# A change to a kernel

A Trainium2 kernel in Tile. Each change is traced through the code before it is run; then its result is given, and at the end why.

## The inputs

From the reference program:

~~~python
D_MODEL = 2048
BATCH = 1
SEQ = 256
DEPTH = 2
DEC_BATCH = 1
DEC_SEQ = 64
PAST_LEN = 512
CHUNK = 64
N_EVEN = (DEPTH + 1) // 2
N_ODD = DEPTH // 2
MLA_HEADS = 8
Q_RANK = 512
KV_RANK = 512
NOPE_DIM = 128
ROPE_DIM = 64
V_DIM = 128
ROPE_THETA = 10000.0
MLA_SCALE = (NOPE_DIM + ROPE_DIM) ** -0.5
MLA_QBLK = 128
MASK_NEG = -1e30
POOL_WINDOWS = (2, 4, 8, 16)
POOL_GROUPS = len(POOL_WINDOWS)
POOL_WIDTH = D_MODEL - MLA_HEADS * V_DIM
POOL_GROUP_DIM = POOL_WIDTH // POOL_GROUPS
POOL_KEEP = max(POOL_WINDOWS) - 1
IN_EVEN = Q_RANK + KV_RANK + ROPE_DIM + POOL_WIDTH
C_HEADS = 16
HEAD_F = 128
HEAD_I = D_MODEL // C_HEADS
C_FDIM = C_HEADS * HEAD_F
C_IDIM = C_HEADS * HEAD_I
IN_ODD = 2 * C_FDIM + 2 * C_IDIM
HGRN_BLK = 32
F_MIN = 1e-30
D_FF = 5632
CONV_W = 3
EPS = 1e-6
kernel_name = "mla_pool_hgrn2_convffn_stream_step"
F32 = jnp.float32
~~~

The reference program's inputs, by name, type and shape:

~~~text
x_prompt: float32 [1, 256, 2048]
x_sample: float32 [1, 64, 2048]
cache_mla_latent: float32 [1, 1, 512, 512]
cache_mla_krope: float32 [1, 1, 512, 64]
state_pool: float32 [1, 1, 15, 1024]
state_hgrn: float32 [1, 1, 16, 128, 128]
state_ffn_conv: float32 [2, 1, 2, 11264]
g_mix: float32 [2, 2048]
g_ffn: float32 [2, 2048]
g_final: float32 [2048]
w_in_a: float32 [1, 2048, 2112]
g_qa: float32 [1, 512]
w_qb: float32 [1, 512, 1536]
g_kva: float32 [1, 512]
w_uk: float32 [1, 512, 8, 128]
w_uv: float32 [1, 512, 8, 128]
w_pool: float32 [1, 4, 256, 256]
pool_scale: float32 [1, 1024]
w_out_a: float32 [1, 2048, 2048]
w_in_c: float32 [1, 2048, 8192]
lb_param: float32 [1, 2048]
g_onorm: float32 [1, 128]
w_out_c: float32 [1, 2048, 2048]
w_up: float32 [2, 2048, 11264]
conv_w: float32 [2, 3, 11264]
conv_b: float32 [2, 11264]
w_down: float32 [2, 5632, 2048]
~~~

## The kernel

This version passes the check below. Parts that the changes do not touch are left out, as marked.

~~~python
import numpy as np
import concourse.bacc as bacc
import concourse.bass as bass
import concourse.tile as tile
from concourse import mybir
from concourse.bass_utils import run_bass_kernel_spmd
F32 = mybir.dt.float32
F32R = mybir.dt.float32r
U8 = mybir.dt.uint8
AF = mybir.ActivationFunctionType
ALU = mybir.AluOpType
AX = mybir.AxisListType
P = 128
D = 2048
KD = D // P
LP, LS = 256, 64
T = LP + LS
PAST = 512
NKEY = T + PAST
DFF = 5632
MFF = DFF // P
QF = 11
NQ = MFF // QF
HEADS = 8
RD = 64
SCALE = (128 + RD) ** -0.5
CHEADS = 16
EPS = 1e-6
F_MIN = 1e-30
MASKED = -1e30
WINDOWS = (2, 4, 8, 16)
KEEP = 15
SUB = 8
CH = 8
RAW = 4
AHEAD = 3
NTILES = 6160
V_MIX, V_FFN, V_FIN, V_QA, V_KVA, V_PS, V_LB, V_ON, V_CNT, NV = 0, 32, 64, 80, 84, 88, 96, 112, 113, 129
LEVELS = (2, 4, 8, 16, 32, 64)
STACKED = (8, 9)
class Trunk:
    def __init__(self, nc, tc, io):
        self.nc, self.tc, self.io = nc, tc, io
        self.order = []
        self.uid = 0
        self.pending = []
        self.bgs = []
        self.next_hi = self.next_lo = 0
    def name(self, s="t"):
        self.uid += 1
        return f"{s}{self.uid}"
    def psum(self):
        return self.ps.tile([P, 512], F32, tag="ps", name=self.name("ps"))
    def quad(self, dt=F32):
        return self.qp.tile([P, 4, T], dt, tag="q", name=self.name("q"))
    def tmp(self, tag, shape, dt=F32, bufs=2, pool=None):
        return (pool or self.tp).tile(shape, dt, tag=tag, bufs=bufs, name=self.name(tag))
    def load_chunk(self, c):
        if c * CH >= NTILES:
            return
        t = self.wp.tile([P, CH, P], F32, tag="raw", bufs=RAW, name=self.name("raw"))
        self.nc.sync.dma_start(t, self.io["w"][c].rearrange("p (t m) -> p t m", t=CH))
        self.raw[c] = t
    def warm(self, func):
        t = self.cp.tile([P, 1], F32, tag="warm", bufs=1, name=self.name("warm"))
        self.nc.scalar.activation(t, self.eps, func)
    def split_hi(self, s):
        per = CH // SUB
        c, o = s // per, (s % per) * SUB
        hi = self.wp.tile([P, SUB, P], F32R, tag="whi", bufs=AHEAD + 1, name=self.name("whi"))
        self.nc.scalar.copy(hi, self.raw[c][:, o:o + SUB])
        self.whl[s] = [hi, None]
    def split_lo(self, s):
        per = CH // SUB
        c, o = s // per, (s % per) * SUB
        lo = self.wp.tile([P, SUB, P], F32R, tag="wlo", bufs=AHEAD + 1, name=self.name("wlo"))
        self.nc.vector.tensor_tensor(lo, self.raw[c][:, o:o + SUB], self.whl[s][0].bitcast(F32), op=ALU.subtract)
        self.whl[s][1] = lo
        if s in STACKED:
            self.nc.scalar.copy(self.whl[s][0][:, :, RD:], lo[:, :, RD:])
        if o + SUB == CH:
            del self.raw[c]
            self.load_chunk(c + RAW)
    def split_ahead(self, hi, lo):
        last = NTILES // SUB - 1
        while self.next_hi <= min(hi, last):
            self.split_hi(self.next_hi)
            self.next_hi += 1
        while self.next_lo <= min(lo, last):
            self.split_lo(self.next_lo)
            self.next_lo += 1
    def next_w(self, key, k, m):
        n = len(self.order)
        self.order.append((key, k, m))
        s, i = divmod(n, SUB)
        if i == 0:
            self.whl.pop(s - 1, None)
            self.split_ahead(s + AHEAD, s + AHEAD - 1)
        if i == 5:
            self.split_ahead(-1, s + AHEAD)
        hi, lo = self.whl[s]
        self.wpos = hi, lo, i
        return hi[:, i], lo[:, i]
    def next_w2(self, key, k, m):
        self.next_w(key, k, m)
        self.next_w(key, k, m + 1)
        hi, lo, i = self.wpos
        assert i % 2 == 1
        return tuple(t[:, i - 1:i + 1].rearrange("p a m -> p (a m)") for t in (hi, lo))
    def later(self, tiles, fn):
        self.pending.append([tiles, fn])
    def flush(self):
        while self.pending:
            todo, self.pending = self.pending, []
            for _, fn in todo:
                fn()
    def tick(self):
        for e in self.pending:
            e[0] -= 1
        due = [e for e in self.pending if e[0] <= 0]
        if due:
            self.pending = [e for e in self.pending if e[0] > 0]
            for e in due:
                e[1]()
        for e in list(self.bgs):
            e[1] -= 1
            if e[1] <= 0:
                self.step_bg(e)
    def add_bg(self, gen, delay):
        self.bgs.append([gen, delay])
    def step_bg(self, e):
        try:
            e[1] = next(e[0])
        except StopIteration:
            self.bgs.remove(e)
    def drain_bg(self):
        while self.bgs:
            self.step_bg(self.bgs[0])
    def mm(self, acc, key, k, m, xs, first, last):
        wh, wl = self.next_w(key, k, m)
        xh, xl = xs
        t = self.nc.tensor
        t.matmul(acc, wh, xh, start=first, stop=False)
        t.matmul(acc, wh, xl, start=False, stop=False)
        t.matmul(acc, wl, xh, start=False, stop=last)
        self.tick()
    def gemm(self, key, ms, ks, xs, evac, first=1, rest=1, tail=0, on_k=None, before=None):
        groups = [ms[:first]]
        i = first
        while i < len(ms):
            groups.append(ms[i:i + rest])
            i += rest
        for gi, g in enumerate(groups):
            accs = [self.psum()[:, :T] for _ in g]
            if gi == 0 and tail:
                steps = [(j, k) for j in range(len(g)) for k in ks[:-tail]]
                steps += [(j, k) for j in range(len(g)) for k in ks[-tail:]]
            else:
                steps = [(j, k) for k in ks for j in range(len(g))]
            for j, k in steps:
                if gi == 0 and on_k is not None and j == 0:
                    on_k(k)
                self.mm(accs[j], key, k, g[j], xs(k), k == ks[0], k == ks[-1])
            if gi == 0 and before is not None:
                before()
            for j, m in enumerate(g):
                evac(m, accs[j])
    def split_scaled(self, hi, lo, src, g, wait=0):
        self.nc.scalar.activation(hi, src, AF.Copy, scale=g)
        self.soon(wait, lambda: self.nc.vector.scalar_tensor_tensor(
            lo, src, g, hi.bitcast(F32), op0=ALU.mult, op1=ALU.subtract))
    def split_plain(self, hi, lo, src, wait=0):
        self.nc.scalar.copy(hi, src)
        self.soon(wait, lambda: self.nc.vector.tensor_tensor(lo, src, hi.bitcast(F32), op=ALU.subtract))
    def soon(self, wait, fn):
        if wait:
            self.later(wait, fn)
        else:
            fn()
    def new_ssq(self):
        return self.cp.tile([P, T], F32, tag="ssq", bufs=2, name=self.name("ssq"))
    def add_sq(self, ssq, src, first, wait=0):
        nc = self.nc
        if first:
            nc.scalar.activation(ssq, src, AF.Square)
        else:
            sq = self.cp.tile([P, T], F32, tag="sq", bufs=2, name=self.name("sq"))
            nc.scalar.activation(sq, src, AF.Square)
            self.soon(wait, lambda: nc.vector.tensor_add(ssq, ssq, sq))
    def halves(self, src, tag, pool):
        hi, lo = (pool.tile([P, T], F32R, tag=t, bufs=b, name=self.name(t)) for t, b in tag)
        self.split_plain(hi, lo, src)
        return hi, lo
    def sums(self, p, mat, parts):
        for i, x in enumerate(parts):
            self.nc.tensor.matmul(p, mat, x, start=i == 0, stop=i == 1)
    def std(self, parts, n):
        p = self.psum()[:, :T]
        self.sums(p, self.ones_r, parts)
        std = self.cp.tile([P, T], F32, tag="std", bufs=1, name=self.name("std"))
        self.nc.scalar.activation(std, p, AF.Sqrt, bias=self.eps, scale=1.0 / n)
        return std
    def rstd(self, std, tag="rstd", bufs=2, pool=None):
        r = (pool or self.cp).tile([P, T], F32, tag=tag, bufs=bufs, name=self.name(tag))
        self.nc.vector.reciprocal(r, std)
        return r
    def vec(self, i):
        return self.vecs[:, i:i + 1]
    def xt(self, k):
        return self.x[k // 4][:, k % 4]
    def begin_norm(self, gbase):
        self.xh = [self.quad(F32R) for _ in range(4)]
        self.xl = [self.quad(F32R) for _ in range(4)]
        self.ssq = self.new_ssq()
        self.gbase = gbase
    def prep(self, k, wait=2):
        src = self.xt(k)
        self.split_scaled(self.xh[k // 4][:, k % 4], self.xl[k // 4][:, k % 4], src, self.vec(self.gbase + k), wait)
        self.add_sq(self.ssq, src, k == 0, wait)
    def ssq_parts(self, ssq):
        return self.halves(ssq, (("sq", 2), ("sq", 2)), self.cp)
    def end_norm(self):
        parts = self.ssq_parts(self.ssq)
        def end():
            std = self.std(parts, D)
            self.later(3, lambda: setattr(self, "r", self.rstd(std)))
        self.later(4, end)
    def spread(self, held, evac, start, step):
        for i, (m, acc) in enumerate(held):
            self.later(start + step * i, lambda m=m, acc=acc: evac(m, acc))
    def xs(self, k):
        return self.xh[k // 4][:, k % 4], self.xl[k // 4][:, k % 4]
    def add_x(self, m, acc):
        self.nc.vector.tensor_add(self.xt(m), acc, self.xt(m))
    def run(self):
        nc, tc, io = self.nc, self.tc, self.io
        with (
            tc.tile_pool(name="cp", bufs=1) as self.cp,
            tc.tile_pool(name="wp", bufs=1) as self.wp,
            tc.tile_pool(name="qp", bufs=20) as self.qp,
            tc.tile_pool(name="ps", bufs=8, space=bass.MemoryType.PSUM) as self.ps,
        ):
            cp = self.cp
            self.eps = cp.tile([P, 1], F32, name="eps")
            nc.gpsimd.memset(self.eps, EPS)
            self.warm(AF.Sqrt)
            self.vecs = cp.tile([P, NV], F32, name="vecs")
            self.x = [self.quad() for _ in range(4)]
            self.raw, self.whl = {}, {}
            nc.gpsimd.dma_start(self.vecs, io["vecs"])
            self.first = []
            for i in range(2):
                t = self.wp.tile([P, CH, P], F32, tag="raw", bufs=RAW, name=self.name("raw"))
                src = io["w"][0].rearrange("p (t m) -> p t m", t=CH)
                nc.sync.dma_start(t[:, :CH // 2], src[:, i * CH // 2:(i + 1) * CH // 2])
                self.first.append(t)
                nc.sync.dma_start(self.x[0][:, i], io["x"][0, :, i])
            for k in range(2, 4):
                nc.sync.dma_start(self.x[0][:, k], io["x"][0, :, k])
            self.load_chunk(1)
            nc.sync.dma_start(self.x[1], io["x"][1])
            self.load_chunk(2)
            self.mats = cp.tile([P, 5, P], F32, name="mats")
            self.ones, self.ident, self.perm, self.fold, self.fold_perm = (self.mats[:, i] for i in range(5))
            self.layer0()
            self.ffn(0, V_MIX + KD)
            self.layer1()
            self.ffn(1, None)
            self.final()
        assert len(self.order) == NTILES, len(self.order)
    def layer0(self):
        nc, tc, io = self.nc, self.tc, self.io
        with tc.tile_pool(name="l0", bufs=1) as self.tp:
            tp = self.tp
            self.latT = tp.tile([P, 4, NKEY], F32, name="latT")
            self.kpe = tp.tile([P, NKEY], F32, name="kpe")
            self.latn = tp.tile([P, 5, 512], F32, name="latn")
            self.rope = tp.tile([P, 2, T], F32, name="rope")
            self.misc = (
                (self.latT[:, :, T:], io["latT"]),
                (self.kpe[:, T:], io["kpe"]),
                (self.latn[LS:, 0], io["latn"][LS:, 0]), (self.latn[:, 1:], io["latn"][:, 1:]),
            )
            with tc.tile_pool(name="l0a", bufs=1) as self.sp:
                ys = self.project()
                self.flush()
            with tc.tile_pool(name="l0b", bufs=1) as self.sp:
                self.attention(ys)
    def project(self):
        nc, io = self.nc, self.io
        poolst = self.sp.tile([P, 8, KEEP], F32, name="poolst")
        poolout = self.sp.tile([P, 8, 2, KEEP], F32, name="poolout")
        def load_misc():
            for dst, src in (*self.misc, (poolst, io["poolst"])):
                nc.sync.dma_start(dst, src)
        self.later(50, load_misc)
        self.begin_norm(V_MIX)
        hi = self.wp.tile([P, SUB, P], F32R, tag="whi", bufs=AHEAD + 1, name="whi_first")
        lo = self.wp.tile([P, SUB, P], F32R, tag="wlo", bufs=AHEAD + 1, name="wlo_first")
        self.whl[0] = [hi, lo]
        self.next_hi = self.next_lo = 1
        for k in range(2):
            c = slice(k * SUB // 2, (k + 1) * SUB // 2)
            raw = self.first[k][:, :SUB // 2]
            nc.scalar.copy(hi[:, c], raw)
            self.prep(k, 0)
            nc.vector.tensor_tensor(lo[:, c], raw, hi[:, c].bitcast(F32), op=ALU.subtract)
            self.load_chunk(RAW - 1 + k)
            nc.sync.dma_start(self.x[2 + k], io["x"][2 + k])
        nc.sync.dma_start(self.mats, io["mats"])
        nc.sync.dma_start(self.rope, io["rope"])
        self.split_ahead(1, 1)
        self.prep(2, 0)
        self.mats_r = self.tp.tile([P, 3, P], F32R, name="mats_r")
        self.ones_r = self.cp.tile([P, P], F32R, name="ones_r")
        def round_mats():
            nc.scalar.copy(self.ones_r, self.ones)
            nc.scalar.copy(self.mats_r, self.mats[:, 2:])
        self.later(50, round_mats)
        self.perm_r, self.fold_r, self.fold_perm_r = (self.mats_r[:, i] for i in range(3))
        def on_k(k):
            if k + 3 < KD:
                self.prep(k + 3)
        ckv = self.quad()
        st = {}
        def evac_kv(m, acc):
            if m == 0:
                st["ssq"] = self.new_ssq()
            nc.vector.tensor_tensor(ckv[:, m], acc, self.r, op=ALU.mult)
            self.add_sq(st["ssq"], ckv[:, m], m == 0, 2)
        pre = []
        self.gemm("kv", list(range(4)), list(range(KD)), self.xs, lambda m, acc: pre.append((m, acc)), first=4,
                  on_k=on_k)
        self.later(2, self.end_norm)
        self.spread(pre, evac_kv, 12, 4)
        acc = self.psum()[:, :T]
        for k in range(KD):
            w, _ = self.next_w("rope", k, 0)
            assert len(self.order) - 1 - k == STACKED[0] * SUB
            for i, x in enumerate(self.xs(k)):
                nc.tensor.matmul(acc, w, x, start=k == i == 0, stop=k == KD - 1 and i == 1)
            self.tick()
        kr = self.tmp("kr", [P, T], bufs=1)
        nc.vector.tensor_tensor(kr, acc, self.r, op=ALU.mult)
        self.later(4, lambda: self.rotate(kr, [(self.kpe[:, :T], slice(0, P), slice(0, T))], True))
        self.later(14, lambda: nc.gpsimd.dma_start(io["o_kpe"], self.kpe[:RD, :T]))
        def lat_std():
            parts = self.ssq_parts(st["ssq"])
            self.later(4, lambda: st.update(std=self.std(parts, 512)))
        def lat_norm():
            rkv = self.rstd(st["std"], tag="rkv", bufs=1, pool=self.tp)
            for m in range(4):
                nc.vector.scalar_tensor_tensor(
                    self.latT[:, m, :T], ckv[:, m], self.vec(V_KVA + m), rkv, op0=ALU.mult, op1=ALU.mult)
            nc.gpsimd.dma_start(io["o_lat"], self.latT[:, :, :T])
            self.lath, self.latl = self.quad(F32R), self.quad(F32R)
            nc.scalar.copy(self.lath[:, :, :LP], self.latT[:, :, :LP])
            self.later(4, lambda: nc.vector.tensor_tensor(
                self.latl[:, :, :LP], self.latT[:, :, :LP], self.lath[:, :, :LP].bitcast(F32), op=ALU.subtract))
        def lat_tr():
            p = self.psum()
            for m in range(4):
                nc.tensor.transpose(p[:LS, m * P:(m + 1) * P], self.latT[:, m, LP:T], self.ident)
            nc.scalar.copy(self.latn[:LS, 0], p[:LS])
        self.later(16, lat_std)
        self.later(24, lat_norm)
        self.later(48, lat_tr)
        cq = self.quad()
        sq = {}
        def evac_q(m, acc):
            if m == 0:
                sq["ssq"] = self.new_ssq()
                sq["h"], sq["l"] = self.quad(F32R), self.quad(F32R)
            nc.vector.tensor_tensor(cq[:, m], acc, self.r, op=ALU.mult)
            self.add_sq(sq["ssq"], cq[:, m], m == 0, 2)
            self.split_scaled(sq["h"][:, m], sq["l"][:, m], cq[:, m], self.vec(V_QA + m), 2)
        self.gemm("q", list(range(4)), list(range(KD)), self.xs, evac_q)
        def q_std():
            parts = self.ssq_parts(sq["ssq"])
            self.later(4, lambda: sq.update(std=self.std(parts, 512)))
        def q_norm():
            self.rq = self.rstd(sq["std"], tag="rq", bufs=1, pool=self.tp)
        self.later(8, q_std)
        self.later(15, q_norm)
        self.qn = (sq["h"], sq["l"])
        ph = [self.quad(F32R) for _ in range(2)]
        pl = [self.quad(F32R) for _ in range(2)]
        NE = KEEP + LP + KEEP + LS
        def evac_z(m, acc):
            g = m // 2
            w = WINDOWS[g]
            z = self.tmp("z", [P, NE], pool=self.sp)
            nc.gpsimd.memset(z[:, :KEEP], 0.0)
            nc.gpsimd.tensor_copy(z[:, KEEP + LP:2 * KEEP + LP], poolst[:, m])
            nc.vector.tensor_tensor(z[:, KEEP:KEEP + LP], acc[:, :LP], self.r[:, :LP], op=ALU.mult)
            nc.vector.tensor_tensor(z[:, 2 * KEEP + LP:], acc[:, LP:], self.r[:, LP:], op=ALU.mult)
            nc.gpsimd.tensor_copy(poolout[:, m, 0], z[:, LP:LP + KEEP])
            nc.gpsimd.tensor_copy(poolout[:, m, 1], z[:, NE - KEEP:])
            s, h, lo = z, 1, 0
            while h < w:
                n = self.tmp("zs", [P, NE], pool=self.sp)
                nc.vector.tensor_add(n[:, lo + h:], s[:, lo + h:], s[:, lo:NE - h])
                s, lo, h = n, lo + h, 2 * h
            p = self.tmp("p", [P, T], bufs=1, pool=self.sp)
            for a, b, o in ((KEEP, LP, 0), (2 * KEEP + LP, LS, LP)):
                nc.vector.scalar_tensor_tensor(
                    p[:, o:o + b], s[:, a:a + b], 1.0 / w, z[:, a:a + b], op0=ALU.mult, op1=ALU.subtract)
            e = w - 1
            nc.vector.tensor_tensor(p[:, :e], s[:, KEEP:KEEP + e], self.vecs[:, V_CNT:V_CNT + e], op=ALU.mult)
            nc.vector.tensor_tensor(p[:, :e], p[:, :e], z[:, KEEP:KEEP + e], op=ALU.subtract)
            self.split_plain(ph[m // 4][:, m % 4], pl[m // 4][:, m % 4], p, 2)
            if m == 1:
                nc.gpsimd.dma_start(io["o_pool"], poolout)
        self.gemm("z", [6, 7, 4, 5, 2, 3, 0, 1], list(range(KD)), self.xs, evac_z)
        yh = [self.quad(F32R) for _ in range(2)]
        yl = [self.quad(F32R) for _ in range(2)]
        def evac_p(m, acc):
            self.split_scaled(yh[m // 4][:, m % 4], yl[m // 4][:, m % 4], acc, self.vec(V_PS + m))
        for g in reversed(range(4)):
            self.gemm(f"pool{g}", [0, 1], [0, 1],
                      lambda k, g=g: (ph[g // 2][:, (2 * g + k) % 4], pl[g // 2][:, (2 * g + k) % 4]),
                      lambda m, acc, g=g: evac_p(2 * g + m, acc))
        def ys(k):
            k -= 8
            return yh[k // 4][:, k % 4], yl[k // 4][:, k % 4]
        return ys
    def rotate(self, a, outs, fold=False):
        nc = self.nc
        parts = self.halves(a, (("rt1", 1), ("rt2", 1)), self.tp)
        def turn():
            p = self.psum()[:, :T]
            self.sums(p, self.fold_perm_r if fold else self.perm_r, parts)
            src = a
            if fold:
                src = self.psum()[:, :T]
                self.sums(src, self.fold_r, parts)
            t1 = self.tmp("rt1", [P, T], bufs=1)
            t2 = self.tmp("rt2", [P, T], bufs=1)
            nc.vector.tensor_tensor(t1, src, self.rope[:, 0], op=ALU.mult)
            nc.vector.tensor_tensor(t2, p, self.rope[:, 1], op=ALU.mult)
            for dst, rows, cols in outs:
                nc.vector.tensor_add(dst, t1[rows, cols], t2[rows, cols])
        self.later(4, turn)
    def attention(self, yp):
        nc, tc, io = self.nc, self.tc, self.io
        def pool_half(a, b, **kw):
            self.gemm("wo_a", list(range(a, b)), list(reversed(range(8, 16))), yp, self.add_x, **kw)
        pool_half(0, 6, first=2, tail=2)
        bdq = self.quad()
        bd = [bdq.rearrange("p a t -> p (a t)")[:, i * 640:(i + 1) * 640] for i in range(2)]
        nc.gpsimd.memset(bdq, 0.0)
        yh = [self.quad(F32R) for _ in range(2)]
        yl = [self.quad(F32R) for _ in range(2)]
        pt = self.sp.tile([P, 11, P], F32, name="pt")
        pts = pt[:, :5]
        ptp = pt[:, 5:].rearrange("p (h i) q -> p h (i q)", h=2)
        nc.gpsimd.memset(pt[:, 4], 0.0)
        qn = self.qn
        uks = {}
        def load_uk(j):
            uks[j] = self.tmp("ukt", [P, 2, 512], bufs=1, pool=self.sp)
            nc.sync.dma_start(uks[j], io["ukT"][2 * j:2 * j + 2].rearrange("h d r -> d h r"))
        def part_a(j):
            uk = uks.pop(j)
            qq = self.quad()
            qf = qq[:, :2]
            ql = qq[:, 2:].rearrange("p a t -> p (a t)")[:, :512].rearrange("p (r h q) -> p r h q", r=4, h=2)
            kq = self.quad().rearrange("p a t -> p (a t)")
            kn = kq[:, :512].rearrange("p (h k) -> p h k", h=2)
            b = bd[j % 2]
            def evac_n(m, acc):
                nc.vector.tensor_tensor(qf[:, m % 2], acc, self.rq, op=ALU.mult)
            def evac_r(m, acc):
                kr = self.tmp("kr", [P, T], bufs=1)
                nc.vector.tensor_tensor(kr, acc, self.rq, op=ALU.mult)
                outs = []
                for h in range(2):
                    rows = slice(h * 64, (h + 1) * 64)
                    outs.append((b[rows, h * LP:(h + 1) * LP], rows, slice(0, LP)))
                    outs.append((b[rows, 2 * LP + h * LS:2 * LP + (h + 1) * LS], rows, slice(LP, T)))
                self.later(3, lambda: self.rotate(kr, outs))
            xs = lambda k: (qn[0][:, k], qn[1][:, k])
            self.gemm("qb", [2 * j, 2 * j + 1], list(range(4)), xs, evac_n)
            self.gemm("qb", [8 + j], list(range(4)), xs, evac_r)
            for hh in range(2):
                acc = self.psum()[:, :LP]
                for r in range(4):
                    wh, wl = self.next_w(f"kn{2 * j + hh}", r, 0)
                    xh, xl = self.lath[:, r, :LP], self.latl[:, r, :LP]
                    nc.tensor.matmul(acc, wh, xh, start=r == 0, stop=False)
                    nc.tensor.matmul(acc, wh, xl, start=False, stop=False)
                    nc.tensor.matmul(acc, wl, xh, start=False, stop=r == 3)
                    self.tick()
                nc.scalar.copy(kn[:, hh], acc)
                if hh == 0:
                    p = self.psum().rearrange("p (r h q) -> p r h q", r=4, h=2)
                    for r in range(4):
                        for h in range(2):
                            nc.tensor.matmul(p[:, r, h], uk[:, h, r * P:(r + 1) * P], qf[:, h, LP:],
                                             start=True, stop=True)
                    nc.vector.tensor_copy(ql, p)
            return qf, ql, kn, kq[:, 512:].rearrange("p (h k) -> p h k", h=2)
        def part_b(j, qs):
            qf, ql, kn, pp = qs
            b = bd[j % 2]
            pq = self.quad().rearrange("p a t -> p (a t)")[:, :9 * LS]
            st = self.tmp("sm", [P, 5, 8], pool=self.sp)
            finish = lambda: None
            def norm(u, v, out):
                if u == 4:
                    nc.vector.tensor_add(v[:, 4:5], v[:, 4:5], v[:, 5:6])
                nc.vector.reciprocal(v[:, 6:7], v[:, 4:5])
                nc.vector.tensor_scalar_mul(out, out, v[:, 6:7])
# ... lines 514 to 560 left out
        def part_e():
            oq = self.quad(F32R).rearrange("p a t -> p (a t)")[:, :1024].rearrange("p (s c) -> p s c", s=2)
            p = self.psum()
            for r in range(4):
                for kt in range(5):
                    nc.tensor.matmul(p[:, r * P:(r + 1) * P], self.latn[:, kt, r * P:(r + 1) * P],
                                     pts[:, kt], start=kt == 0, stop=kt == 4)
            self.split_plain(oq[:, 0], oq[:, 1], p)
            return oq.rearrange("p s (r c) -> p s r c", r=4)
        def part_f(j, oq):
            accs = [self.psum()[:, :2 * P] for _ in range(3)]
            ws = []
            def three(acc, xh, xl, w, r):
                nc.tensor.matmul(acc, xh, w[0], start=r == 0, stop=False)
                nc.tensor.matmul(acc, xl, w[0], start=False, stop=False)
                nc.tensor.matmul(acc, xh, w[1], start=False, stop=r == 3)
# ... lines 577 to 593 left out
        def part_g(j, v):
            t = self.psum()[:, :P]
            nc.tensor.transpose(t, v[:, 512:640], self.ident)
            for hh in range(2):
                h = 2 * j + hh
                y = self.psum()[:, :LP]
                vh = [v[:, kt * 256 + hh * P:kt * 256 + (hh + 1) * P] for kt in range(2)]
                nc.tensor.matmul(y, vh[0], ptp[:, hh, :LP], start=True, stop=False)
                nc.tensor.matmul(y[:, P:], vh[1], ptp[:, hh, LP:], start=False, stop=True)
                hi, lo = yh[h // 4][:, h % 4], yl[h // 4][:, h % 4]
                self.split_plain(hi[:, LP:], lo[:, LP:], t[:, hh * LS:(hh + 1) * LS])
                self.split_plain(hi[:, :LP], lo[:, :LP], y)
# ... lines 606 to 630 left out
        accs = [self.psum()[:, :T] for _ in range(4)]
# ... lines 632 to 636 left out
        def evac(m, acc):
            self.add_x(m, acc)
            self.prep(m)
# ... lines 640 to 651 left out
    def ffn(self, l, next_g):
        nc, tc, io = self.nc, self.tc, self.io
        with tc.tile_pool(name=f"ffn{l}", bufs=1) as self.tp:
            cw = self.tp.tile([P, 2 * MFF, 6], F32, name=self.name("cw"))
            nc.gpsimd.dma_start(cw, io["conv"][l])
            cs = self.tp.tile([P, 2 * MFF, 2, 2], F32, name=self.name("cs"))
            NE = 4 + T
            held = {}
            def conv(m, acc):
                hx = self.tmp("hx", [P, NE], bufs=4)
                nc.gpsimd.memset(hx[:, 0:2], 0.0)
                nc.gpsimd.tensor_copy(hx[:, 2 + LP:4 + LP], cw[:, m, 4:6])
                nc.vector.tensor_tensor(hx[:, 2:2 + LP], acc[:, :LP], self.r[:, :LP], op=ALU.mult)
                nc.vector.tensor_tensor(hx[:, 4 + LP:], acc[:, LP:], self.r[:, LP:], op=ALU.mult)
                nc.gpsimd.tensor_copy(cs[:, m, 0], hx[:, LP:LP + 2])
                nc.gpsimd.tensor_copy(cs[:, m, 1], hx[:, NE - 2:])
                c = self.tmp("c", [P, NE - 2], bufs=4)
                nc.scalar.activation(c, hx[:, 2:], AF.Identity, bias=cw[:, m, 3:4], scale=cw[:, m, 2:3])
                return hx, c
            def taps(m, hx, c):
                nc.vector.scalar_tensor_tensor(c, hx[:, 1:NE - 1], cw[:, m, 1:2], c, op0=ALU.mult, op1=ALU.add)
                nc.vector.scalar_tensor_tensor(c, hx[:, :NE - 2], cw[:, m, 0:1], c, op0=ALU.mult, op1=ALU.add)
            def evac_up(m, acc):
                hx, c = conv(m, acc)
                def rest_a():
                    taps(m, hx, c)
                    s = self.tmp("sa", [P, NE - 2])
                    nc.scalar.activation(s, c, AF.Silu)
                    held[m] = s
                def rest_b(uh=uh, ul=ul):
                    taps(m, hx, c)
                    s = held.pop(m - MFF)
                    u = self.tmp("u", [P, T])
                    nc.vector.tensor_tensor(u[:, :LP], s[:, :LP], c[:, :LP], op=ALU.mult)
                    nc.vector.tensor_tensor(u[:, LP:], s[:, LP + 2:], c[:, LP + 2:], op=ALU.mult)
                    i = (m - MFF) % QF
                    self.split_plain(uh[i // 4][:, i % 4], ul[i // 4][:, i % 4], u, 2)
# ... lines 689 to 695 left out
                    def hold(m, acc):
                        pre.append((m, acc))
# ... lines 698 to 712 left out
                def evac_down(m, acc):
                    self.add_x(m, acc)
                    if last:
                        if next_g is not None:
                            self.prep(m)
                        else:
                            self.final_tile(m)
# ... lines 720 to 724 left out
    def layer1(self):
        nc, tc, io = self.nc, self.tc, self.io
        with tc.tile_pool(name="l1", bufs=1) as self.tp:
            tp = self.tp
            self.masks = tp.tile([P, 5, 32], U8, name="masks")
# ... lines 730 to 732 left out
            self.vz = tp.tile([P, 2, P], F32, name="vz")
            nc.gpsimd.memset(self.vz, 0.0)
            lbs = tp.tile([P, 4, CHEADS], F32, name="lbs")
# ... lines 736 to 765 left out
                def rest_f():
                    k = d["hk"] = self.tmp("hk", [P, 2 * T], bufs=2)
                    for j in range(2):
                        h, c = 2 * pr + j, slice(j * T, (j + 1) * T)
                        nc.vector.tensor_scalar(s[:, c], s[:, c], oml[:, h:h + 1], lb[:, h:h + 1],
                                                op0=ALU.mult, op1=ALU.add)
                    nc.vector.tensor_scalar_max(t, s, F_MIN)
                    nc.vector.tensor_scalar(k, s, -1.0, 1.0, op0=ALU.mult, op1=ALU.add)
                def rest_qg():
                    nc.vector.tensor_tensor(t, t, s, op=ALU.mult)
# ... lines 776 to 793 left out
            def evac2(m, acc):
                self.add_x(m, acc)
                self.prep(m)
            self.gemm("wo_c", list(range(KD)), list(range(8, 16)), ys, evac2)
            self.flush()
    def hgrn(self, pr, d):
        while self.turn_of < pr:
            yield 1
        yield from self.recur(pr, d)
        self.turn_of = pr + 1
    def recur(self, pr, d):
        nc, io = self.nc, self.io
        NW = 5
# ... lines 807 to 809 left out
        at = self.tmp("at", [P, NW, P], bufs=1)
# ... lines 811 to 813 left out
        def win(t, w):
            return t[:, w * P:(w + 1) * P]
        def five(fn):
            a, b = self.psum(), self.psum()
            for w in (0, 1, 3, 4, 2):
                fn(a[:, w * P:(w + 1) * P] if w < 4 else b[:, :P], w)
            return a.rearrange("p (w c) -> p w c", c=P), b[:, :P].rearrange("p (w c) -> p w c", c=P)
        def block(i, n=32):
            return slice(i * n, (i + 1) * n)
        def level(kk, qq):
            p = self.psum()
            for w in range(NW):
                for g in range(4):
                    nc.tensor.matmul(p[block(g), block(w)], win(kk, w)[:, block(g)], win(qq, w)[:, block(g)],
                                     start=True, stop=True)
            return p[:, :NW * 32].rearrange("p (w c) -> p w c", c=32)
        def cross32(kk, qq):
            p = self.psum()
            for w in range(NW):
                for g in (0, 2):
                    nc.tensor.matmul(p[block(g), block(w)], win(kk, w)[:, block(g)], win(qq, w)[:, block(g + 1)],
                                     start=True, stop=True)
            return p[:, :NW * 32].rearrange("p (w c) -> p w c", c=32)
        def cross64(kk, qq):
            p = self.psum()
            for i in range(2):
                for g in range(4):
                    w = 3 * (g // 2) + i
                    nc.tensor.matmul(p[block(g), block(i, 64)], win(kk, w)[:, block(g % 2)], win(qq, w)[:, 64:],
                                     start=True, stop=True)
            return p[:, :P].rearrange("p (i c) -> p i c", c=64)
        def place(i, p):
            nc.vector.copy_predicated(ad, self.masks[:, i:i + 1].to_broadcast([P, NW, 32]), p)
        def turn(src, name, via):
            dst = self.tmp(name, [P, NW, P], bufs=1)
            tb = self.tmp(via, [P, NW, P], bufs=1)
            nc.vector.transpose(tb.rearrange("p w c -> p (w c)"), src)
            def moves():
                for i in range(4):
                    for g in range(4):
                        h = (g + i) % 4
                        o, t = dst[block(g), :, block(h)], tb[block(h), :, block(g)]
                        if g % 2 or (i % 2 and g):
                            nc.scalar.copy(o, t)
                            yield 1
                        else:
                            nc.gpsimd.tensor_copy(o, t)
            return dst, moves()
        def pairs(t):
            return t.rearrange("p (b two) -> p b two", two=2)
# ... lines 864 to 866 left out
        nc.vector.reciprocal(rf, f2[:, :, 1])
        nc.scalar.copy(pairs(k0)[:, :, 0], k2[:, :, 0])
        yield 2
        nc.vector.tensor_tensor(pairs(k0)[:, :, 1], k2[:, :, 1], rf, op=ALU.mult)
# ... lines 871 to 880 left out
        def factors(hb):
            nonlocal tot
            nb = T // hb
            tv = tot.rearrange("p (b two) -> p b two", two=2)
            tot = self.tmp(f"tot{hb}", [P, nb], bufs=1)
            nc.vector.tensor_tensor(tot, tv[:, :, 0], tv[:, :, 1], op=ALU.mult)
            return tv, (((0, 2), (3, 5)) if hb == 64 else ((0, nb),))
        def scale(hb, tv, ranges, src, dst, half):
            sv, dv = (t.rearrange("p (b two h) -> p b two h", two=2, h=hb) for t in (src, dst))
            for a, b in ranges:
                if dst is not src:
                    nc.scalar.copy(dv[:, a:b, 1 - half], sv[:, a:b, 1 - half])
                nc.vector.tensor_tensor(dv[:, a:b, half], sv[:, a:b, half],
                                        tv[:, a:b, 1 - half:2 - half].to_broadcast([P, b - a, hb]), op=ALU.mult)
        def two(hb, qa, ka, qn, kn, first):
            for p in first:
                p()
                yield 2
            f = factors(hb)
            scale(hb, *f, qa, qa, 1)
            yield 2
            scale(hb, *f, ka, ka, 0)
            yield 2
            f = factors(2 * hb)
            scale(2 * hb, *f, qa, qn, 1)
            yield 2
            scale(2 * hb, *f, ka, kn, 0)
            yield 4
        yield 10
        p0, p1 = level(k0, q), level(k, qb)
        yield 2
        yield from two(2, qb, k, q, kb, [lambda: place(0, p0), lambda: place(1, p1)])
        p0, p1 = level(k, qb), level(kb, q)
        yield 2
        vt, vmoves = turn(d["hv"], "vt", "on")
        for n in two(8, q, kb, qb, k, [lambda: place(2, p0), lambda: place(3, p1)]):
            yield n
            next(vmoves, None)
        p0, p1 = level(kb, q), cross32(k, qb)
        yield 2
        def put32():
            place(4, p0)
            for g in (0, 2):
                nc.scalar.copy(at[block(g), :, block(g + 1)], p1[block(g)])
        put32()
        yield 2
        q = qb
# ... lines 928 to 932 left out
        for g in range(4):
            nc.gpsimd.tensor_copy(at[block(g), :, block(g)], ad[block(g)])
        yield 2
        yield next(vmoves, 2)
# ... lines 937 to 942 left out
        for j in range(2):
            nc.scalar.copy(at[:64, 3 * j:3 * j + 2, 64:], p[block(j, 64)])
        yield from vmoves
        kt, kmoves = turn(k, "kt", "on")
        yield from kmoves
        yield 3
        nc.gpsimd.tensor_copy(self.vz[:LS, 0], vt[:LS, 2])
        nc.gpsimd.tensor_copy(self.vz[LS:, 1], vt[LS:, 2])
        yield 4
        sa, sb = self.psum(), self.psum()
        for j in range(2):
            for i in range(2):
                w = 3 * j + i
                nc.tensor.matmul(sa[:, (2 * i + j) * P:(2 * i + j + 1) * P], kt[:, w], vt[:, w], start=True, stop=True)
        nc.tensor.matmul(sb[:, :2 * P], kt[:, 2], self.vz.rearrange("p j v -> p (j v)"), start=True, stop=True)
        s1 = self.tmp("s1", [P, 2, P], bufs=1)
        so = self.tmp("so", [P, 2, 2, P], bufs=1)
        nc.scalar.copy(s1, sa[:, :2 * P].rearrange("p (j v) -> p j v", v=P))
        yield 2
        for j in range(2):
            nc.vector.scalar_tensor_tensor(so[:, j, 0], s1[:, j], tot[:, 3 * j + 1:3 * j + 2],
                                           sa[:, (2 + j) * P:(3 + j) * P], op0=ALU.mult, op1=ALU.add)
            nc.vector.scalar_tensor_tensor(so[:, j, 1], s0[:, j], ts[:, 4 + j:5 + j],
                                           sb[:, j * P:(j + 1) * P], op0=ALU.mult, op1=ALU.add)
        nc.gpsimd.dma_start(io["o_hgrn"][2 * pr:2 * pr + 2].rearrange("h d a v -> d h a v"), so)
        yield 3
        def out(o, w):
            nc.tensor.matmul(o, at[:, w], vt[:, w], start=True, stop=w in (0, 3))
            if w in (1, 4):
                nc.tensor.matmul(o, win(q, w), s1[:, w // 3], start=False, stop=True)
            if w == 2:
                for j in range(2):
                    nc.tensor.matmul(o[block(j, LS)], q[:, LP + j * LS:LP + (j + 1) * LS], s0[:, j], start=False, stop=True)
        oa, ob = five(out)
        on = self.tmp("on", [P, NW, P], bufs=1)
# ... lines 978 to 981 left out
        nc.vector.reduce_sum(st[:, 0, :NW], on, axis=AX.X)
        nc.scalar.activation(st[:, 1, :NW], st[:, 0, :NW], AF.Sqrt, bias=self.eps, scale=1.0 / P)
        yield 5
        nc.vector.reciprocal(st[:, 2, :NW], st[:, 1, :NW])
# ... lines 986 to 991 left out
        nc.vector.scalar_tensor_tensor(g, y, self.vec(V_ON), g, op0=ALU.mult, op1=ALU.mult)
# ... lines 993 to 997 left out
        for hi, lo, src in parts:
            nc.scalar.copy(hi, src)
        yield 3
        for hi, lo, src in parts:
            nc.vector.tensor_tensor(lo, src, hi.bitcast(F32), op=ALU.subtract)
    def final_tile(self, m):
        src, dst, g = self.xt(m), self.xg[m // 4][:, m % 4], self.vec(V_FIN + m)
        if m < KD - 1:
            self.add_sq(self.ssq, src, m == 0)
            self.nc.scalar.activation(dst, src, AF.Copy, scale=g)
            return
        self.sq_last = self.cp.tile([P, T], F32, tag="sq", bufs=2, name="sq_last")
        self.nc.scalar.activation(self.sq_last, src, AF.Square)
        self.nc.vector.tensor_scalar_mul(dst, src, g)
    def final(self):
        nc, io = self.nc, self.io
# ... lines 1014 to 1016 left out
        banks = {}
        def sum_up(sq, first):
            for (a, n), p in zip(chunks, sums):
                t.matmul(p[:n, :1], sq[:, a:a + n], self.ones[:, :1], start=first, stop=not first)
        def turn(i, c):
            a, n = chunks[c]
            p = banks[i, c] = self.psum()
            for j in range(4):
                t.transpose(p[:n, j * P:(j + 1) * P], self.xg[i][:, j, a:a + n], self.ident)
        rr = self.cp.tile([P, 2, 3], F32, name="rr")
# ... lines 1027 to 1030 left out
        def factor(c):
            (a, n), p = chunks[c], sums[c]
            nc.scalar.activation(rr[:n, 0, c:c + 1], p[:n, :1], AF.Sqrt, bias=self.eps[:n], scale=1.0 / D)
            nc.vector.reciprocal(rr[:n, 1, c:c + 1], rr[:n, 0, c:c + 1])
# ... lines 1035 to 1054 left out
    mats = np.zeros((P, 5, P), np.float32)
# ... lines 1056 to 1065 left out
    rope = np.stack([np.concatenate([c, c, c, c]), np.concatenate([-s, s, -s, s])], axis=1)
# ... lines 1067 to 1073 left out
def columns(v):
    return np.asarray(v, np.float32).reshape(-1, P).T
def kernel(x_prompt, x_sample, cache_mla_latent, cache_mla_krope, state_pool, state_hgrn, state_ffn_conv,
           g_mix, g_ffn, g_final, w_in_a, g_qa, w_qb, g_kva, w_uk, w_uv, w_pool, pool_scale, w_out_a,
           w_in_c, lb_param, g_onorm, w_out_c, w_up, conv_w, conv_b, w_down):
    A = np.asarray
    mats, rope, masks = constants()
# ... lines 1081 to 1103 left out
    vecs = np.concatenate([
        columns(A(g_mix)), columns(A(g_ffn)), columns(g_final), columns(A(g_qa)[0]), columns(A(g_kva)[0]),
        columns(A(pool_scale)[0]), columns(A(lb_param)[0]), columns(A(g_onorm)[0]),
        np.broadcast_to((1.0 / np.arange(1, 17)).astype(np.float32), (P, 16)),
    ], axis=1)
# ... lines 1109 to 1127 left out
    io = {n: nc.dram_tensor(n, a.shape, mybir.dt.from_np(a.dtype), kind="ExternalInput").ap() for n, a in ins.items()}
    io["w"] = nc.dram_tensor("w", (NTILES // CH, P, CH * P), F32, kind="ExternalInput").ap()
    for n, s in outs.items():
        io[n] = nc.dram_tensor(n, s, F32, kind="ExternalOutput").ap()
# ... lines 1132 to 1136 left out
    for n, (key, k, m) in enumerate(trunk.order):
# ... lines 1138 to 1142 left out
    kpe = r["o_kpe"].T
# ... lines 1144 to 1146 left out
    C = np.ascontiguousarray
# ... lines 1148 to 1155 left out
~~~

## The check

Each version is built for the chip and then run in the instruction-level simulator with its race detector on. The run must end, and the outputs must be finite and agree with the reference within bounds. A version can fail by a data race, a semaphore race, a deadlock, NaN or inf, wrong values, a read of memory that it has not written, or a refusal by the build. The simulator fills memory that was never written with NaN and refuses most reads of bytes that still belong to an earlier tile. Tile gives a tile its slot at its first write; tiles of one tag take their slots in the order in which the code first writes them, while other ready work may be reordered; a deadlock over slots is found when the kernel is built.

## Change 1, to the kernel above

~~~diff
--- before.py
+++ after.py
@@ -37,7 +37,7 @@
 NTILES = 6160
 V_MIX, V_FFN, V_FIN, V_QA, V_KVA, V_PS, V_LB, V_ON, V_CNT, NV = 0, 32, 64, 80, 84, 88, 96, 112, 113, 129
 LEVELS = (2, 4, 8, 16, 32, 64)
-STACKED = (8, 9)
+STACKED = (12, 13)
 class Trunk:
     def __init__(self, nc, tc, io):
         self.nc, self.tc, self.io = nc, tc, io
@@ -93,11 +93,12 @@
         n = len(self.order)
         self.order.append((key, k, m))
         s, i = divmod(n, SUB)
+        ahead = min(AHEAD, 1 + s // 2)
         if i == 0:
             self.whl.pop(s - 1, None)
-            self.split_ahead(s + AHEAD, s + AHEAD - 1)
+            self.split_ahead(s + ahead, s + ahead - 1)
         if i == 5:
-            self.split_ahead(-1, s + AHEAD)
+            self.split_ahead(-1, s + ahead)
         hi, lo = self.whl[s]
         self.wpos = hi, lo, i
         return hi[:, i], lo[:, i]
@@ -242,26 +243,31 @@
         ):
             cp = self.cp
             self.eps = cp.tile([P, 1], F32, name="eps")
-            nc.gpsimd.memset(self.eps, EPS)
-            self.warm(AF.Sqrt)
             self.vecs = cp.tile([P, NV], F32, name="vecs")
+            self.mats = cp.tile([P, 5, P], F32, name="mats")
+            self.ones, self.ident, self.perm, self.fold, self.fold_perm = (self.mats[:, i] for i in range(5))
             self.x = [self.quad() for _ in range(4)]
             self.raw, self.whl = {}, {}
-            nc.gpsimd.dma_start(self.vecs, io["vecs"])
-            self.first = []
-            for i in range(2):
-                t = self.wp.tile([P, CH, P], F32, tag="raw", bufs=RAW, name=self.name("raw"))
-                src = io["w"][0].rearrange("p (t m) -> p t m", t=CH)
-                nc.sync.dma_start(t[:, :CH // 2], src[:, i * CH // 2:(i + 1) * CH // 2])
-                self.first.append(t)
-                nc.sync.dma_start(self.x[0][:, i], io["x"][0, :, i])
-            for k in range(2, 4):
-                nc.sync.dma_start(self.x[0][:, k], io["x"][0, :, k])
+            nc.vector.memset(self.mats[:, 0], 0.0)
+            nc.gpsimd.memset(self.eps, EPS)
+            nc.scalar.dma_start(self.xt(0), io["x"][0, :, 0])
+            self.warm(AF.Sqrt)
+            nc.sync.dma_start(self.vecs, io["vecs"])
+            first = self.wp.tile([P, CH, P], F32, tag="raw", bufs=RAW, name=self.name("raw"))
+            self.raw[0] = first
+            src = io["w"][0].rearrange("p (t m) -> p t m", t=CH)
+            for a, b in ((0, 4), (4, 8)):
+                nc.sync.dma_start(first[:, a:b], src[:, a:b])
+            nc.sync.dma_start(self.xt(1), io["x"][0, :, 1])
             self.load_chunk(1)
-            nc.sync.dma_start(self.x[1], io["x"][1])
+            nc.sync.dma_start(self.x[0][:, 2:], io["x"][0, :, 2:])
             self.load_chunk(2)
-            self.mats = cp.tile([P, 5, P], F32, name="mats")
-            self.ones, self.ident, self.perm, self.fold, self.fold_perm = (self.mats[:, i] for i in range(5))
+            nc.sync.dma_start(self.x[1][:, :2], io["x"][1, :, :2])
+            self.load_chunk(3)
+            nc.sync.dma_start(self.x[1][:, 2:], io["x"][1, :, 2:])
+            junk = self.psum()
+            for _ in range(8):
+                nc.tensor.matmul(junk[:, :P], self.mats[:, 0], self.mats[:, 0], start=True, stop=True)
             self.layer0()
             self.ffn(0, V_MIX + KD)
             self.layer1()
@@ -299,18 +305,25 @@
         lo = self.wp.tile([P, SUB, P], F32R, tag="wlo", bufs=AHEAD + 1, name="wlo_first")
         self.whl[0] = [hi, lo]
         self.next_hi = self.next_lo = 1
-        for k in range(2):
-            c = slice(k * SUB // 2, (k + 1) * SUB // 2)
-            raw = self.first[k][:, :SUB // 2]
-            nc.scalar.copy(hi[:, c], raw)
-            self.prep(k, 0)
-            nc.vector.tensor_tensor(lo[:, c], raw, hi[:, c].bitcast(F32), op=ALU.subtract)
-            self.load_chunk(RAW - 1 + k)
-            nc.sync.dma_start(self.x[2 + k], io["x"][2 + k])
-        nc.sync.dma_start(self.mats, io["mats"])
-        nc.sync.dma_start(self.rope, io["rope"])
-        self.split_ahead(1, 1)
-        self.prep(2, 0)
+        raw = self.raw.pop(0)
+        def low(a, b):
+            nc.vector.tensor_tensor(lo[:, a:b], raw[:, a:b], hi[:, a:b].bitcast(F32), op=ALU.subtract)
+        nc.vector.tensor_copy(hi[:, :4], raw[:, :4])
+        self.split_scaled(self.xh[0][:, 0], self.xl[0][:, 0], self.xt(0), self.vec(V_MIX))
+        nc.scalar.copy(hi[:, 4:], raw[:, 4:])
+        self.add_sq(self.ssq, self.xt(0), True)
+        low(0, 4)
+        low(4, 8)
+        self.prep(1, 0)
+        self.load_chunk(RAW)
+        def more(i):
+            nc.sync.dma_start(self.x[i], io["x"][i])
+        def consts():
+            nc.sync.dma_start(self.mats, io["mats"])
+            nc.sync.dma_start(self.rope, io["rope"])
+        self.later(8, lambda: more(2))
+        self.later(16, lambda: more(3))
+        self.later(24, consts)
         self.mats_r = self.tp.tile([P, 3, P], F32R, name="mats_r")
         self.ones_r = self.cp.tile([P, P], F32R, name="ones_r")
         def round_mats():
@@ -318,9 +331,6 @@
             nc.scalar.copy(self.mats_r, self.mats[:, 2:])
         self.later(50, round_mats)
         self.perm_r, self.fold_r, self.fold_perm_r = (self.mats_r[:, i] for i in range(3))
-        def on_k(k):
-            if k + 3 < KD:
-                self.prep(k + 3)
         ckv = self.quad()
         st = {}
         def evac_kv(m, acc):
@@ -328,11 +338,38 @@
                 st["ssq"] = self.new_ssq()
             nc.vector.tensor_tensor(ckv[:, m], acc, self.r, op=ALU.mult)
             self.add_sq(st["ssq"], ckv[:, m], m == 0, 2)
-        pre = []
-        self.gemm("kv", list(range(4)), list(range(KD)), self.xs, lambda m, acc: pre.append((m, acc)), first=4,
-                  on_k=on_k)
+        cq = self.quad()
+        sq = {}
+        def evac_q(m, acc):
+            if m == 0:
+                sq["ssq"] = self.new_ssq()
+                sq["h"], sq["l"] = self.quad(F32R), self.quad(F32R)
+            nc.vector.tensor_tensor(cq[:, m], acc, self.r, op=ALU.mult)
+            self.add_sq(sq["ssq"], cq[:, m], m == 0, 2)
+            self.split_scaled(sq["h"][:, m], sq["l"][:, m], cq[:, m], self.vec(V_QA + m), 2)
+        group = [("kv", m) for m in range(4)] + [("q", m) for m in range(2)]
+        accs = [self.psum()[:, :T] for _ in group]
+        t = nc.tensor
+        for k in range(KD):
+            if k:
+                for (key, m), acc in zip(group, accs):
+                    self.mm(acc, key, k, m, self.xs(k), False, k == KD - 1)
+                if k + 2 < KD:
+                    self.prep(k + 2)
+                continue
+            ws = [self.next_w(key, k, m) for key, m in group]
+            xh, xl = self.xs(k)
+            for acc, (wh, _) in zip(accs, ws):
+                t.matmul(acc, wh, xh, start=True, stop=False)
+            for acc, (wh, _) in zip(accs, ws):
+                t.matmul(acc, wh, xl, start=False, stop=False)
+            for acc, (_, wl) in zip(accs, ws):
+                t.matmul(acc, wl, xh, start=False, stop=False)
+                self.tick()
+            self.prep(2)
         self.later(2, self.end_norm)
-        self.spread(pre, evac_kv, 12, 4)
+        self.spread(list(zip(range(4), accs[:4])), evac_kv, 12, 4)
+        self.spread(list(zip(range(2), accs[4:])), evac_q, 28, 4)
         acc = self.psum()[:, :T]
         for k in range(KD):
             w, _ = self.next_w("rope", k, 0)
@@ -343,7 +380,7 @@
         kr = self.tmp("kr", [P, T], bufs=1)
         nc.vector.tensor_tensor(kr, acc, self.r, op=ALU.mult)
         self.later(4, lambda: self.rotate(kr, [(self.kpe[:, :T], slice(0, P), slice(0, T))], True))
-        self.later(14, lambda: nc.gpsimd.dma_start(io["o_kpe"], self.kpe[:RD, :T]))
+        self.later(28, lambda: nc.gpsimd.dma_start(io["o_kpe"], self.kpe[:RD, :T]))
         def lat_std():
             parts = self.ssq_parts(st["ssq"])
             self.later(4, lambda: st.update(std=self.std(parts, 512)))
@@ -362,26 +399,17 @@
             for m in range(4):
                 nc.tensor.transpose(p[:LS, m * P:(m + 1) * P], self.latT[:, m, LP:T], self.ident)
             nc.scalar.copy(self.latn[:LS, 0], p[:LS])
-        self.later(16, lat_std)
-        self.later(24, lat_norm)
-        self.later(48, lat_tr)
-        cq = self.quad()
-        sq = {}
-        def evac_q(m, acc):
-            if m == 0:
-                sq["ssq"] = self.new_ssq()
-                sq["h"], sq["l"] = self.quad(F32R), self.quad(F32R)
-            nc.vector.tensor_tensor(cq[:, m], acc, self.r, op=ALU.mult)
-            self.add_sq(sq["ssq"], cq[:, m], m == 0, 2)
-            self.split_scaled(sq["h"][:, m], sq["l"][:, m], cq[:, m], self.vec(V_QA + m), 2)
-        self.gemm("q", list(range(4)), list(range(KD)), self.xs, evac_q)
+        self.later(20, lat_std)
+        self.later(28, lat_norm)
+        self.later(52, lat_tr)
+        self.gemm("q", [2, 3], list(range(KD)), self.xs, evac_q)
         def q_std():
             parts = self.ssq_parts(sq["ssq"])
             self.later(4, lambda: sq.update(std=self.std(parts, 512)))
         def q_norm():
             self.rq = self.rstd(sq["std"], tag="rq", bufs=1, pool=self.tp)
-        self.later(8, q_std)
-        self.later(15, q_norm)
+        self.later(20, q_std)
+        self.later(27, q_norm)
         self.qn = (sq["h"], sq["l"])
         ph = [self.quad(F32R) for _ in range(2)]
         pl = [self.quad(F32R) for _ in range(2)]
@@ -440,7 +468,7 @@
             nc.vector.tensor_tensor(t2, p, self.rope[:, 1], op=ALU.mult)
             for dst, rows, cols in outs:
                 nc.vector.tensor_add(dst, t1[rows, cols], t2[rows, cols])
-        self.later(4, turn)
+        self.later(16 if fold else 4, turn)
     def attention(self, yp):
         nc, tc, io = self.nc, self.tc, self.io
         def pool_half(a, b, **kw):
@@ -906,7 +934,7 @@
             yield 2
             scale(2 * hb, *f, ka, kn, 0)
             yield 4
-        yield 10
+        yield 16 if pr == 1 else 10
         p0, p1 = level(k0, q), level(k, qb)
         yield 2
         yield from two(2, qb, k, q, kb, [lambda: place(0, p0), lambda: place(1, p1)])
~~~

### Trace

1. Hunks.
- H1: `STACKED` becomes (12, 13); tags `whi`, `wlo`.
- H2: `next_w` ramps the lookahead with `ahead`.
- H3: `run` reorders the loads, uses one `raw` tile for chunk 0, memsets `mats[:, 0]`, adds eight `junk` matmuls on tag `ps`.
- H4: the first split is rewritten; `x[2]`, `x[3]`, `mats`, `rope` loads are deferred to ticks 8, 16, 24.
- H5: `on_k` is removed.
- H6: kv0-3 and q0-1 accumulate together in six `ps` tiles; `cq` is created earlier; two spreads.
- H7: the `o_kpe` store moves to 28.
- H8: `lat_*` move to 20, 28, 52; gemm q covers [2, 3]; `q_std`, `q_norm` move to 20, 27.
- H9: `turn` with fold waits 16.
- H10: one longer yield in `recur` for pr 1.

2. STACKED. The group takes 6 × 16 = 96 weights, so rope starts at n = 96 = 12 × 8 and covers s = 12, 13. The assert holds. `NTILES` is unchanged: 96 + 16 + 32 = 144 = 64 + 16 + 64.

3. Does `whl[s]` hold both halves in time? s=0: ahead 1; i=0 splits hi 1, i=5 lo 1. s=1: hi 2, then lo 2. s=2: ahead 2; hi 3, 4 and lo 3, then lo 4. s=4: ahead 3, as before. At k=0 the six weights are n = 0..5, all from `whl[0]`. With CH = SUB each `split_lo(s)` loads chunk s+4; chunks 0-3 load in `run`, chunk 4 in `project`, and its slot frees once `low(4, 8)` has read chunk 0.

4. New operands. `junk` reads `mats[:, 0]`, written by the vector memset. The `consts` DMA overwrites it, traced later, at tick 24; `round_mats` reads it at tick 50. `hi[:, :4]` is now an F32R destination of `nc.vector.tensor_copy`. `split_lo` has VectorE write F32R already by `tensor_tensor`; the Trainium skill does not say whether a copy is treated otherwise. This stays a build risk. `nc.scalar.dma_start` is fp32 to fp32, no cast.

5. Ticks of the group: trip k ends at tick 6(k+1). `prep(2)` runs at tick 6, its lo at 8, used from 13. `prep(8)` runs at tick 48 − 6 = 42, after `more(2)` at 8. `prep(15)` at 84, lo at 86, used from 91; the `ssq` add at 86 precedes `end_norm` at 98. All x reads follow their loads.

6. Timeline after the group, with G = tick 96. `end_norm` G+2, `std` G+6, `self.r` G+9. `evac_kv` G+12, 16, 20, 24. `evac_q` G+28, G+32. Rope loop G+1..G+16, then `kr`. `rotate` G+20, `turn` G+36, `o_kpe` store G+44, after its write. `lat_std` G+36, its std G+40, `lat_norm` G+44, `lat_tr` G+68. Gemm q2 runs G+17..G+32, so `evac_q(0)` at G+28 creates `sq` before `evac_q(2)`; q3 ends at G+48. `q_std` G+68, std G+72, `q_norm` G+75. No name is read before it is set.

7. PSUM, 8 slots. `junk` has no reader and frees after its matmuls. Six accs, the rope acc and the std tile make 8 at G+6. The std tile frees at its Sqrt, kv0 at G+12, so q2 finds a slot at G+17. At G+36: q3 plus two in `turn`. No cycle here.

8. `ssq`, bufs 2: norm tile first, `st["ssq"]` at G+12, `sq["ssq"]` at G+28. The norm tile's last reader is at G+2, so the slot is free.

9. Tag `sq`, bufs 2, tiles in code order. `add_sq` writes `sq` on ScalarE and defers its reader `tensor_add` by 2 ticks. kv1-3 at G+16, 20, 24 are read at G+18, 22, 26. At tick G+32 `evac_q(1)` writes tile A, reader due G+34. Directly after that tick the gemm calls `evac_q(2)`: tile B, reader due G+34. Two live tiles fit two slots. At G+36 `ssq_parts` takes two `sq` tiles, after both readers; `std` reads them at G+40. `evac_q(3)` at G+48 is read at G+50. At G+68 two more, read at G+72. The tag closes.

10. `std`, bufs 1: written G+6, read G+9; written G+40, read G+44; written G+72, read G+75. No overlap.

11. `rt1`, `rt2`, `kr`, bufs 1. `halves` at G+20 writes the parts; `turn` at G+36 reads them by `sums` before `t1`, `t2` are written. `turn` allocates `p` and `src` with free banks by step 7. `kr` is next used in attention.

12. Tag `q`, 20 slots of `[P, 4, T]`. First writes: x 4; xh, xl 8 (12); `ckv` G+12 (13); `cq` G+28 (14); `sq["h"]` G+28 (15), `sq["l"]` G+30 (16); `lath` G+44 (17), `latl` G+48 (18). `ckv` frees after `lat_norm` at G+44, leaving 17. `cq` frees after the deferred readers at G+50, leaving 16. The z gemm starts at G+49; `ph[1]`, `pl[1]` come at G+64, G+66 (18), and `ph[0]`, `pl[0]` with m=2, the fifth tile (20). `yh`, `yl` come after z ends, when xh, xl are done. The peak is 20 and fits.

13. Is the tile creation order a hazard? Slots go at first write, so creating `cq` early costs nothing.

14. `lat_tr` at G+68 writes `latn[:LS, 0]` from `latT` written at G+44; `load_misc` at tick 50 writes disjoint parts. `self.rq` at G+75 lies inside the z gemm, ahead of attention. `poolst` loads at tick 50, first read at G+64.

15. Does the sync queue block in a cycle? Order: vecs, chunk 0, x1, chunk 1, x2-3, chunk 2, x[1] first half, chunk 3, second half, chunk 4 (waits for chunk 0's readers, which need only chunk 0), chunk 5 at n=5, `more(2)`, and so on. Each chunk load is traced after the last reader of the tile it replaces. In `whi`, throughout `project`, hi s+ahead is written after the matmuls on s−1 are traced; at most 4 are live. At k=0 hi 1 and lo 1 take free slots. None of these waits points to later code.

16. Values. The k=0 trip sets `start=True` once per bank, each acc in its own tile, and the last `mm` stops. `sq["ssq"]`: Square at G+28 first, adds at G+34 twice and G+50, read at G+68. `st["ssq"]` is complete at G+26. The host packs weights by `trunk.order`, in lines partly left out.

17. H10. The longer yield delays `recur` for pr 1 by 6 ticks against the layer1 gemm. Whether this crosses a bufs limit depends on lines of layer1 that are left out.

18. Weighing. No printed line shows a fault. The riskiest new access is the pair `evac_q(1)`, `evac_q(2)` at G+32, holding both `sq` slots; `self.later(20, lat_std)` puts the next `sq` writes at G+36, after the readers at G+34. Open risks are the F32R vector copy and H10. The forecast is a pass.

Verdict before the run: it passes the check (chance of passing: 80 in 100).

### Result

The version passed the check. It also gave the right result on a Trainium2 chip.

## Why change 1 passed

A near version deadlocked:

~~~text
DeadlockException: Deadlock detected!
Tile raw128_803 (needed by I-804, InstDMACopy from kernel.py::62) is waiting for a slot of tag 'raw' of pool 'wp' (bufs=4); all of that tag's slots are held by raw107_698, raw114_739, raw91_625, raw98_657.
Tile sq117_756 (needed by I-758, InstTensorTensor from kernel.py::175) is waiting for a slot of tag 'sq' of pool 'cp' (bufs=2); all of that tag's slots are held by sq115_752, sq116_755.
If the tiles on a line above must be live at the same time, raise bufs= for their tag or give some of them another tag.
  line 1160, in kernel: with tile.TileContext(nc) as tc:
~~~

From that version to this one:

~~~diff
--- before.py
+++ after.py
@@ -400,7 +400,7 @@
                 nc.tensor.transpose(p[:LS, m * P:(m + 1) * P], self.latT[:, m, LP:T], self.ident)
             nc.scalar.copy(self.latn[:LS, 0], p[:LS])
-        self.later(16, lat_std)
-        self.later(24, lat_norm)
-        self.later(48, lat_tr)
+        self.later(20, lat_std)
+        self.later(28, lat_norm)
+        self.later(52, lat_tr)
         self.gemm("q", [2, 3], list(range(KD)), self.xs, evac_q)
         def q_std():
~~~

The tight place is tag `sq` (pool `cp`, `bufs=2`). With G = tick 96, `evac_q(1)` and `evac_q(2)` each write an `sq` tile at G+32, and `add_sq` defers their readers to G+34. `ssq_parts` needs both slots at once. `self.later(20, lat_std)`, registered at G+16, runs it at G+36, after both adds. The rule comes from the code and the message: no third tile of this tag may be written before the last reader of a held one is traced, if that reader then stands behind the write on the same engine and is not moved ahead.

With `self.later(16, lat_std)` it ran at G+32, directly after `evac_q(1)`. By the consecutive numbers that `self.name` gives, `sq115_752` is that square and `sq116_755` the hi half; `sq117_756`, the lo half written by I-758 in `split_plain`, found no slot. The hi half frees only after I-758 reads it, and the square's `tensor_add` is traced later on VectorE; the message shows it was not moved ahead. The `raw` wait likely follows, since `split_lo` readers stand behind I-758. That build gave no program.

The original kernel also had 16, but no `sq` tile was live then: the last kv add was traced 6 ticks earlier, and `evac_q(0)` writes only `ssq`.

The trace in hindsight. The forecast was right. Steps 9 and 18 decided it: they placed both `sq` readers at G+34 and named `self.later(20, lat_std)` as the line that puts the next two writes at G+36. The result settles the F32R `nc.vector.tensor_copy` of step 4 (it built and was right on the chip), the unread `junk` tile of step 7, whose release was a guess about the builder, and the longer yield of step 17. Steps 16 and 17 rested on left-out lines and said so.

To carry over. When a change moves `later` delays or adds evacuations whose readers are deferred, list per tick the writes and last readers of each small-`bufs` tag. A helper such as `ssq_parts` that takes every slot must be traced after those readers of earlier tiles of that tag that would otherwise stand behind its writes on the same engine, unless `bufs=` is raised or some of the tiles get another tag.
